# A change to a kernel

A Trainium2 kernel in raw Bass. Each change is traced through the code before it is run; then its result is given, and at the end why.

## The inputs

From the reference program:

~~~python
D_MODEL = 2048
BATCH = 1
SEQ = 512
DEPTH = 1
HEAD_DIM = 64
RWKV_WIDTH = 3 * D_MODEL // 8
POOL_WIDTH = D_MODEL // 4
SB_WIDTH = D_MODEL - RWKV_WIDTH - POOL_WIDTH
D_MIX = RWKV_WIDTH + POOL_WIDTH + SB_WIDTH
RWKV_HEADS = RWKV_WIDTH // HEAD_DIM
SB_HEADS = SB_WIDTH // HEAD_DIM
DECAY_RANK = 64
ICLR_RANK = 64
POOL_WINDOWS = (2, 4, 8, 16)
POOL_GROUPS = len(POOL_WINDOWS)
POOL_GROUP_WIDTH = POOL_WIDTH // POOL_GROUPS
SB_BLOCK = 128
RMS_EPS = 1e-6
GN_EPS = 64e-5
A_COLS = 4 * RWKV_WIDTH + DECAY_RANK + ICLR_RANK
B_COLS = 2 * POOL_WIDTH
C_COLS = 4 * SB_WIDTH
IN_COLS = A_COLS + B_COLS + C_COLS
_first_inputs = first_inputs
_narrow_inputs = first_inputs
DEPTH_2 = 2
CHUNK = 64
N_LEFT_CHUNKS = 8
BAND = (N_LEFT_CHUNKS + 1) * CHUNK
A_HEADS = 16
A_HEAD_DIM = 64
A_WIDTH = A_HEADS * A_HEAD_DIM
MAX_REL = 128
N_REL = 2 * MAX_REL + 1
S5_WIDTH = D_MODEL // 2
S5_GROUP = 16
S5_GROUPS = S5_WIDTH // S5_GROUP
S5_STATE = 64
DT_MIN = 0.001
DT_MAX = 0.1
EPS = 1e-6
def setup_inputs(seed=0):
    out = dict(first_inputs(seed))
    for name, value in second_inputs(seed + 1).items():
        if name != "x":
            out[name + "_2"] = value
    return out
def setup_inputs(seed=0):
    import zlib
    import numpy as np
    out = dict(_drawn_inputs(seed))
    spreads = {}
    factors = {'k_k': 7.946,
     'norm_even_g_2': 8.0,
     'w_in_even_2': 8.0,
     'rel_bias_2': 8.0,
     's5_lambda_re_2': 64.0,
     's5_lambda_im_2': 64.0,
     's5_log_dt_2': 64.0,
     's5_b_re_2': 64.0,
     's5_b_im_2': 64.0,
     's5_c_re_2': 64.0,
     's5_c_im_2': 64.0,
     's5_d_2': 8.0,
     'w_glu_2': 8.0,
     'b_glu_2': 30.462,
     'w_out_even_2': 8.0,
     'norm_odd_g_2': 8.0,
     'w_in_odd_2': 8.0,
     'b_forget_2': 8.0,
     'w_out_odd_2': 8.0}
    for name, (base, spread) in spreads.items():
        noise = np.random.default_rng([zlib.crc32(name.encode()), seed]).standard_normal(out[name].shape)
        drawn = base * np.exp(spread * noise) if base else spread * noise
        out[name] = __import__('jax').numpy.asarray(drawn.astype(out[name].dtype))
    for name, factor in factors.items():
        out[name] = (out[name] * factor).astype(out[name].dtype)
    return out
~~~

## The kernel

This version passes the check below. Parts that the changes do not touch are left out, as marked.

~~~python
from contextlib import ExitStack
import numpy as np
import concourse.bass as bass
from concourse import mybir
F32 = mybir.dt.float32
F32R = mybir.dt.float32r
I32 = mybir.dt.int32
ACT = mybir.ActivationFunctionType
ALU = mybir.AluOpType
AX = mybir.AxisListType
P = 128
T = 512
# ... lines 13 to 16 left out
RW_PAIRS, POOL_GROUPS, SB_PAIRS, EV_PAIRS, ODD_HEADS = 6, 4, 6, 8, 16
N_WDAD = 0
N_RWKV = 1
N_POOL = N_RWKV + 4 * RW_PAIRS
N_SB = N_POOL + 2 * POOL_GROUPS
# ... lines 22 to 39 left out
PRM_QN = PRM_POOL + POOL_GROUPS
# ... lines 41 to 118 left out
def build_program(nc, stream, x, params, consts, rel_bias, lora, pool_w, s5_b, s5_c, out):
    with ExitStack() as ctx:
# ... lines 121 to 147 left out
        evac_act = sem("evac_act")
# ... lines 149 to 183 left out
        def arrive(eng):
            eng.drain().then_inc(met, 1)
        def meet(eng, k):
            arrive(eng)
            eng.wait_ge(met, 3 * k)
# ... lines 189 to 209 left out
        def gemm(pe, n, par, free=None, act_ready=None, halves=(0, 1), outputs=1):
            for h in halves:
                if h == 0 or outputs == 2:
                    if free is not None:
                        pe.wait_ge(free[0], free[1] + (h if outputs == 2 else 0))
                bank = h if outputs == 2 else par
                slot = 2 * par + h
                pe.wait_ge(split_done, n * 2 + h + 1)
                for j in range(HK):
                    kt = j if outputs == 2 else HK * h + j
                    if act_ready is not None and (outputs == 1 or h == 0):
                        place = kt if len(act_ready) == 2 else act_ready[2].index(kt)
                        pe.wait_ge(act_ready[0], act_ready[1] + place + 1)
                    dst = ps[:, bank, :]
                    first = kt == 0
                    last = kt == (HK - 1 if outputs == 2 else KT - 1)
                    pe.matmul(dst, w_hi[:, slot, j, :], act_hi[:, kt, :], start=first, stop=False)
                    pe.matmul(dst, w_lo[:, slot, j, :], act_hi[:, kt, :], start=False, stop=False)
                    mm = pe.matmul(dst, w_hi[:, slot, j, :], act_lo[:, kt, :], start=False,
                                   stop=last)
                mm.then_inc(pe_half, 1)
# ... lines 231 to 266 left out
        def first_tensor(pe, n, norm):
# ... lines 268 to 292 left out
            arrive(pe)
            gemm(pe, n + 2, n % 2, free=(evac_dve, KT * norm), act_ready=(norm_lo, KT * norm, NORM_ORDER))
# ... lines 295 to 322 left out
        def out_tensor(pe, layer, n0, before):
            pe.wait_ge(evac_act, before)
            gemm_two(pe, n0, mix_lo, KT * layer, k0=EARLY[layer])
            with pe.Fori(1, KT // 2) as two:
                ft = two * 2
                for j in range(2):
                    gemm(pe, ft + (n0 + j), (n0 + j) % 2, free=(evac_dve, ft + (KT * layer + j - 1)))
# ... lines 330 to 361 left out
            def tile(ft, j, more=True):
                if more:
                    cast(act, ft * 2 + 2 * (n0 + j + 2), (2 * (n0 + j)) % 4)
                act.wait_ge(evac_dve, ft + (KT * layer + j + 1))
                square(act, layer + 1, ft + j, j)
                if not last_layer:
                    res_store(act, ft + j).then_inc(res_stored, 16)
                if more:
                    cast(act, ft * 2 + (2 * (n0 + j + 2) + 1), (2 * (n0 + j) + 1) % 4)
                if not last_layer and isinstance(ft, int) and ft + j < PLAIN:
                    plain_round(act, layer + 1, ft + j)
# ... lines 373 to 461 left out
        def evacuated(act, n, body):
            act.wait_ge(pe_half, n * 2 + 2)
            body().then_inc(evac_act, 1)
        def taken(act, n, par, body):
            cast(act, n * 2 + 4, (2 * par) % 4)
            act.wait_ge(pe_half, n * 2 + 2)
            body().then_inc(evac_act, 1)
            cast(act, n * 2 + 5, (2 * par + 1) % 4)
        x_in = mix[:, :].rearrange("p (b d) -> p b d", b=TB)
        x_n = slots(arena, 0, 16).rearrange("p (b d) -> p b d", b=TB)
        x_t = [slots(arena, 10 + ft) for ft in range(KT)]
        x_st = sb("x_st", [P, 3, TB])
        def gain(norm, ft):
            return prm[:, PRM_G + KT * norm + ft:PRM_G + KT * norm + ft + 1]
        def load_tensor(pe):
            pe.wait_ge(consts_loaded, 64)
            def turn(ft, src):
                for b in range(TB):
                    mm = pe.transpose(ps[:, 2 + ft % 4, b * P:(b + 1) * P], src[:, b, ft * P:(ft + 1) * P], ident[:])
                mm.then_inc(x_turned, 1)
            def scaled(ft):
                if ft % 4 == 0:
                    pe.wait_ge(x_scaled, 4 * (TB - 1) + ft // 4 + 1)
                if ft >= 4:
                    pe.wait_ge(norm_lo, ft - 3)
                turn(ft, x_n)
            for ft in range(4):
                scaled(ft)
            gemm_two(pe, N_WDAD, norm_lo, 0, between=lambda kt: scaled(kt + 4) if kt + 4 < KT else None)
            behind = Filler(pe, [(N_RWKV + 1, (N_RWKV + 1) % 2), (N_RWKV + 2, N_RWKV % 2)])
            for ft in range(KT):
                if ft >= 4:
                    pe.wait_ge(x_back, ft - 3)
                turn(ft, x_in)
                behind.steps(2)
        def load_vector(dve):
            for b in range(TB):
                dve.wait_ge(x_root, b + 1)
                nc.vector.reciprocal(x_st[:, 2, b:b + 1], x_st[:, 1, b:b + 1]).then_inc(x_rstd, 1)
                dve.wait_ge(x_rstd, b + 1)
                for c in range(4):
                    cols = slice(c * T, (c + 1) * T)
                    nc.vector.tensor_scalar(x_n[:, b, cols], x_in[:, b, cols], x_st[:, 2, b:b + 1], None,
                                            ALU.mult).then_inc(x_scaled, 1)
            for ft in range(KT):
                dve.wait_ge(norm_hi, ft + 1)
                nc.vector.scalar_tensor_tensor(
                    out=act_lo[:, ft, :], in0=ps[:, 2 + ft % 4, :], scalar=gain(0, ft),
                    in1=act_hi[:, ft, :].bitcast(F32), op0=ALU.mult, op1=ALU.subtract).then_inc(norm_lo, 1)
            for ft in range(KT):
                dve.wait_ge(x_turned, KT + ft + 1)
                nc.vector.tensor_copy(x_t[ft], ps[:, 2 + ft % 4, :]).then_inc(x_back, 1)
        def load_scalar(act):
            for b in range(TB):
                act.dma_start(x_in[:, b, :], x[b * P:(b + 1) * P, :]).then_inc(x_loaded[b], 16)
            act.wait_ge(eps_set, 1)
            cast(act, 0, 0)
            for b in range(TB):
                act.wait_ge(x_loaded[b], 16)
                nc.scalar.activation(slots(arena, 16, 4), x_in[:, b, :], ACT.Square,
                                     accum_out=x_st[:, 0, b:b + 1]).then_inc(x_sq, 1)
                act.wait_ge(x_sq, b + 1)
                nc.scalar.activation(x_st[:, 1, b:b + 1], x_st[:, 0, b:b + 1], ACT.Sqrt, bias=eps[:, 1:2],
                                     scale=1.0 / D).then_inc(x_root, 1)
            for m in (2, 1, 3):
                cast(act, m, m)
            act.wait_ge(consts_loaded, 64)
            for ft in range(KT):
                act.wait_ge(x_turned, ft + 1)
                nc.scalar.activation(act_hi[:, ft, :], ps[:, 2 + ft % 4, :], ACT.Copy,
                                     scale=gain(0, ft)).then_inc(norm_hi, 1)
        def load_store(act, q0):
            for q in range(q0, q0 + 2):
                act.wait_ge(x_back, 4 * q + 4)
                act.dma_start(residual[4 * q:4 * q + 4, :, :].rearrange("a p t -> p a t"),
                              slots(arena, 10 + 4 * q, 4).rearrange("p (a t) -> p a t", a=4)).then_inc(res_stored, 16)
        pl_raw, pl_gate = ([slots(arena, j) for j in two] for two in ((1, 13), (2, 14)))
        pl_w = slots(arena, 0).rearrange("p (g d) -> p g d", g=POOL_GROUPS)
        pl_inv = slots(arena, 3)[:, 0:POOL_GROUPS * 16].rearrange("p (g t) -> p g t", g=POOL_GROUPS)
        pl_sum = [slots(arena, 4), slots(arena, 5)]
        pl_in = slots(arena, 6)
# ... lines 543 to 551 stand in the diff
                if g >= 1:
                    pe.wait_ge(pl_mix, g)
                pe.matmul(ps[:, 2, :], pl_w[:, g, :], pl_in, start=True, stop=True).then_inc(pl_y, 1)
        def pool_scalar(act):
            act.dma_start(slots(arena, 28)[0:16, 0:257], rel_bias).then_inc(bias_ready, 16)
            for g in range(2, POOL_GROUPS):
                n = N_POOL + 2 * g
                act.wait_ge(pl_d, g - 1)
                taken(act, n, n % 2, lambda: nc.scalar.activation(pl_raw[g % 2], ps[:, n % 2, :], ACT.Copy))
                act.wait_ge(pl_mix, g - 1)
                n += 1
                taken(act, n, n % 2, lambda: nc.scalar.activation(pl_gate[g % 2], ps[:, n % 2, :], ACT.Silu))
            act.wait_ge(bias_ready, 18)
            act.dma_start(bias_rows, slots(arena, 27)[0:16, 0:384]).then_inc(bias_stored, 16)
            act.wait_ge(bias_stored, 16)
            casts_ahead(act, N_SB)
        def pool_vector(dve):
            rows, rel = slots(arena, 27)[0:16, 0:384], slots(arena, 28)[0:16, 0:257]
            dve.wait_ge(bias_ready, 16)
            nc.vector.memset(rows, 0.0).then_inc(bias_ready, 1)
            dve.wait_ge(bias_ready, 17)
            nc.vector.tensor_scalar(rows[:, 127:383], rel[:, 256:0:-1], rel[:, 256:257], None,
                                    ALU.subtract).then_inc(bias_ready, 1)
            order = Order(dve, pl_dve)
            dve.wait_ge(pl_const, 32)
            for g in range(POOL_GROUPS):
                window = 2 << g
                n = N_POOL + 2 * g
                dve.wait_ge(evac_act, n + 1)
                cur, shift, k = pl_raw[g % 2], 1, 0
                while shift < window:
                    nxt = pl_sum[k % 2]
                    order.done(nc.vector.tensor_copy(nxt[:, 0:shift], cur[:, 0:shift]))
                    order.then(nc.vector.tensor_tensor(nxt[:, shift:T], cur[:, shift:T],
                                                       cur[:, 0:T - shift], ALU.add))
                    cur, shift, k = nxt, 2 * shift, k + 1
                if g >= 1:
                    dve.wait_ge(pl_y, g)
                mean = pl_sum[k % 2]
                order.done(nc.vector.tensor_tensor(mean[:, 0:16], cur[:, 0:16], pl_inv[:, g, :], ALU.mult))
                order.then(nc.vector.tensor_scalar(mean[:, 16:T], cur[:, 16:T], 1.0 / window, None, ALU.mult))
                nc.vector.tensor_tensor(pl_in, mean, pl_raw[g % 2], ALU.subtract).then_inc(pl_d, 1)
                dve.wait_ge(pl_d, g + 1)
                dve.wait_ge(pl_y, g + 1)
                dve.wait_ge(evac_act, n + 2)
                nc.vector.scalar_tensor_tensor(
                    out=mix_tile(6 + g), in0=ps[:, 2, :], scalar=prm[:, PRM_POOL + g:PRM_POOL + g + 1],
                    in1=pl_gate[g % 2], op0=ALU.mult, op1=ALU.mult).then_inc(pl_mix, 1)
        sq_q, sq_k = slots(arena, 7), slots(arena, 8)
        sb_q, sb_k, sb_v, sb_gate = (slots(arena, i) for i in range(4))
        sb_qn, sb_kn, sb_vt = (slots(arena, i) for i in range(4, 7))
        sb_rt = [slots(arena, 9), slots(arena, 10)]
        ZW = 1280
        sb_m, sb_l_, sb_spt = ([slots(arena, i, 5)[:, h * ZW:(h + 1) * ZW] for h in range(2)] for i in (11, 16, 21))
        sb_wt = sb_l_
        sb_hi, sb_lo = ([slots(arena_r, i, 5)[:, h * ZW:(h + 1) * ZW] for h in range(2)] for i in (11, 16))
        sb_c = slots(arena, 26)
        c_valid, c_neg, c_ntri, c_nones = (sb_c[:, i * P:(i + 1) * P] for i in range(4))
        sb_tri = slots(arena_r, 27)[:, 0:2 * P]
        r_ntri, r_nones = sb_tri[:, 0:P], sb_tri[:, P:2 * P]
        sb_tri_set = sem("sb_tri_set")
        ZOFF = (0, 512, 1024, 896)
        zb = psf[:, 2 * T:2 * T + ZW]
        sb_z = [psf[:, (2 + 3 * h) * T:(2 + 3 * h) * T + ZW] for h in range(2)]
        sb_pe = Steps(sem("sb_pe"), "sumq sumk turn z0 z1 tri0 tri1 pv")
        sb_act = Steps(sem("sb_act"), "rootq rootk vn e0 l0 e1 h0 l1 h1 w0 w1 sqq sqk")
        sb_dve = Steps(sem("sb_dve"), "recq qn reck kn m0 n0 m1 n1 a0 va0 vb0 lo0 a1 va1 vb1 lo1 na0 nb0 na1 nb1 mix")
        def diag(view, which):
            if which == 0:
                return view[:, 0:1152].rearrange("p (a b) -> p a b", b=128)[:, 0:9:4, :]
            return view[:, 896:1024].rearrange("p (a b) -> p a b", a=1)
        class Filler:
            def __init__(self, pe, tiles, shift=0):
                self.pe, self.tiles, self.done, self.shift = pe, tiles, 0, shift
            def steps(self, count):
                for step in range(self.done, min(self.done + count, KT * len(self.tiles))):
                    (n, par), kt = self.tiles[step // KT], step % KT
                    h, j = kt // HK, kt % HK
                    if kt == 0:
                        self.pe.wait_ge(evac_act, n - (1 + self.shift))
                    if j == 0:
                        self.pe.wait_ge(split_done, n * 2 + (h + 1))
                    dst, slot = ps[:, par, :], 2 * par + h
                    self.pe.matmul(dst, w_hi[:, slot, j, :], act_hi[:, kt, :], start=kt == 0, stop=False)
                    self.pe.matmul(dst, w_lo[:, slot, j, :], act_hi[:, kt, :], start=False, stop=False)
                    mm = self.pe.matmul(dst, w_hi[:, slot, j, :], act_lo[:, kt, :], start=False, stop=kt == KT - 1)
# ... lines 638 to 642 left out
        def sb_tensor(pe):
            A, V, S = sb_act, sb_dve, sb_pe
            def unit(u, more):
# ... lines 646 to 657 left out
                pe.wait_ge(evac_act, n + 3)
# ... lines 659 to 672 left out
                if not more:
                    pe.wait_ge(evac_act, N_OUT1)
# ... lines 675 to 705 left out
        def sb_scalar(act):
# ... lines 707 to 718 left out
            def square(u, j):
                act.wait_ge(evac_act, u * 4 + (N_SB + j + 1))
# ... lines 721 to 772 left out
        def sb_vector(dve):
# ... lines 774 to 778 left out
            def unit(u):
# ... lines 780 to 807 left out
                dve.wait_ge(evac_act, u * 4 + (N_SB + 4))
# ... lines 809 to 878 left out
        def rwkv_tensor(pe):
            A, V, S = rw_act, rw_dve, rw_pe
            def unit(u, more):
# ... lines 882 to 884 left out
                def fill(count):
# ... lines 886 to 888 left out
                    for step in steps:
                        j, kt = step // KT, step % KT
                        tile, par = n + (4 + j), (N_RWKV + j) % 2
                        if kt == 0:
                            pe.wait_ge(evac_act, n + (3 + j))
# ... lines 894 to 1080 left out
            gemm(pe, N_RWKV + 3, (N_RWKV + 3) % 2, free=(evac_act, N_RWKV + 2))
# ... lines 1082 to 1087 left out
        def rwkv_scalar(act):
# ... lines 1089 to 1097 left out
            def unit(u, more):
# ... lines 1099 to 1103 left out
                def evac(j):
# ... lines 1105 to 1107 left out
                    nc.scalar.activation(dst, ps[:, par, :], fn).then_inc(evac_act, 1)
# ... lines 1109 to 1169 left out
                else:
                    act.dma_start(pl_w, pool_w.rearrange("g c d -> c g d")).then_inc(pl_const, 16)
                    act.dma_start(slots(arena, 3)[:, 0:POOL_GROUPS * 16],
                                  consts[:, C_INV:C_INV + POOL_GROUPS * 16]).then_inc(pl_const, 16)
# ... lines 1174 to 1206 left out
        def rwkv_vector(dve):
# ... lines 1208 to 1214 left out
            dve.wait_ge(evac_act, 1)
# ... lines 1216 to 1221 left out
            def shift(u, j):
# ... lines 1223 to 1228 left out
                dve.wait_ge(evac_act, u * 4 + (j + 2))
# ... lines 1230 to 1370 left out
        def attention_tensor(pe, at):
            A, V, S = at.act, at.dve, at.pe
            width = P // at.heads
            def unit(u, more):
                n = u * 4 + at.n0
                S.start(u)
                def fill(j):
                    if more:
                        gemm(pe, n + (4 + j), (at.n0 + j) % 2, free=(evac_act, n + (3 + j - at.shift)))
                def early(k0, k1):
                    if not more:
                        if k0 == 0:
                            pe.wait_ge(evac_act, N_OUT3 - at.shift)
                        gemm_two(pe, N_OUT3, mix_lo, KT * at.layer, k0=k0, k1=k1)
                A.wait_before(pe, u)
                pe.wait_ge(evac_act, n + (3 - at.shift))
# ... lines 1387 to 1422 left out
            for j in range(at.heads + 1, 4):
                gemm(pe, at.n0 + j, (at.n0 + j) % 2, free=(evac_act, at.n0 + j - 1 - at.shift))
# ... lines 1425 to 1488 left out
        def attention_vector(dve, at):
            A, V, S = at.act, at.dve, at.pe
            tt, ts = nc.vector.tensor_tensor, nc.vector.tensor_scalar
            def unit(u):
# ... lines 1493 to 1497 left out
                dve.wait_ge(evac_act, u * 4 + (at.n0 + 1 - at.shift))
                V.mark(nc.vector.tensor_copy(at_q, at_q_in), "qc")
                dve.wait_ge(evac_act, u * 4 + (at.n0 + 2 - at.shift))
# ... lines 1501 to 1521 left out
                dve.wait_ge(evac_act, u * 4 + (at.n0 + 4 - at.shift))
# ... lines 1523 to 1547 left out
        def even_tensor(pe):
            A, V, S = ev_act, ev_dve, ev_pe
            def unit(u, j, more):
                n = u * 2 + N_EVEN
                S.start(u)
                def half(tile, h):
                    if more:
                        gemm(pe, n + 2 + tile, (N_EVEN + tile) % 2, free=(evac_act, n + (tile + 1 - EV_LAST)),
# ... lines 1556 to 1579 left out
                if not more:
                    pe.wait_ge(evac_act, GLU_TAKEN)
                    gemm(pe, N_GLU, N_GLU % 2, outputs=2, act_ready=(glu_lo, 0))
# ... lines 1583 to 1595 left out
            def turn(u):
                pe.wait_ge(evac_act, u * 2 + (N_EVEN + 1 - EV_LAST))
# ... lines 1598 to 1665 left out
        def even_vector(dve):
            A, V, S = ev_act, ev_dve, ev_pe
            tt, ts = nc.vector.tensor_tensor, nc.vector.tensor_scalar
            def unit(u):
# ... lines 1670 to 1697 left out
                dve.wait_ge(evac_act, u * 2 + (N_EVEN + 2 - EV_LAST))
# ... lines 1699 to 1731 left out
        def forget_scalar(act):
            act.dma_start(at_cmask, consts[:, C_ODD:C_ODD + P]).then_inc(at_const, 16)
            act.wait_ge(first_summed, 3)
            nc.scalar.activation(fg_t[0], first_out[0][0:FR, :], ACT.Identity,
                                 bias=prm[0:FR, PRM_BF:PRM_BF + 1]).then_inc(evac_act, 1)
            act.wait_ge(first_summed, 4)
            nc.scalar.activation(at_q_in, first_out[1], ACT.Copy, scale=odd.scale).then_inc(evac_act, 1)
# ... lines 1739 to 1746 left out
        def forget_vector(dve):
            dve.wait_ge(at_const, 16)
            dve.wait_ge(evac_act, N_F + 1 - odd.shift)
# ... lines 1750 to 1807 left out
        def s5_tensor(pe):
# ... lines 1809 to 1859 left out
            def tile(i, par, more=True):
                S.start(i)
                n = i * 3 + N_ZB
                bank = (N_ZB + par) % 2
                fill = Filler(pe, [(n + j, (bank + j) % 2) for j in range(3)], 16)
                states_in(i, not (isinstance(i, int) and i == 0))
                fill.steps(27)
                direct(i, not (isinstance(i, int) and i == 0))
                states_out(i, par)
                fill.steps(10)
                if more:
                    form(i + 1, 1 - par)
                fill.rest()
                S.finish()
            for n in range(N_U + 3, N_U + S5_TILES):
                gemm(pe, n, n % 2, free=(evac_act, n - 17))
# ... lines 1876 to 1881 left out
            for n in (N_EVEN, N_EVEN + 1):
                gemm(pe, n, n % 2, free=(evac_act, n - 17))
        def s5_scalar(act):
# ... lines 1885 to 1890 left out
            def take_u(j):
                n = N_U + j
                if j < 2:
                    act.wait_ge(first_summed, j + 1)
                    nc.scalar.activation(mix_tile(8 + j), first_out[j], ACT.Copy).then_inc(evac_act, 1)
# ... lines 1896 to 1929 left out
            def spill(i, j, par):
# ... lines 1931 to 1942 left out
                act.wait_ge(evac_act, n - 15)
                act.dma_start(to.rearrange("a p t -> (a p) t"), place).then_inc(kept, 16)
            def tile(i, later, par, more=True):
                if later:
                    spill(i - 1, 2, 1 - par)
                spill(i, 0, par)
                if more:
                    tables(i + 1, 1 - par)
                if later:
                    act.wait_ge(s5_out, i)
                    gelu(i - 1)
                spill(i, 1, 1 - par)
                if more:
                    copy_in(i + 1, True)
                    matrices(i + 1)
# ... lines 1958 to 2178 left out
            def tile(i, par, more=True):
                rotate(i, par, not (isinstance(i, int) and i == 0))
                if more:
                    make(i + 1, 1 - par)
                output(i)
# ... lines 2184 to 2196 left out
        def glu_tensor(pe):
            for j in range(1, 4):
                n = N_GLU + j
                gemm(pe, n, n % 2, free=(evac_act, GLU_TAKEN + 2 * j - 1), outputs=2)
        def glu_scalar(act):
            act.dma_start(slots(arena, 0, 8).rearrange("p (j t) -> p j t", j=8),
                          gates.rearrange("j p t -> p j t")).then_inc(gate_loaded, 16)
            for o in range(8):
                n, h = N_GLU + o // 2, o % 2
                if h == 0:
                    cast(act, n * 2 + 4, (2 * n) % 4)
                act.wait_ge(pe_half, n * 2 + h + 1)
                if o >= 2:
                    act.wait_ge(glu_mul, o - 1)
                nc.scalar.activation(glu_sg[h], ps[:, h, :], ACT.Sigmoid,
                                     bias=prm[:, PRM_BGLU + o:PRM_BGLU + o + 1]).then_inc(evac_act, 1)
                if h == 1:
                    cast(act, n * 2 + 5, (2 * n + 1) % 4)
        def glu_vector(dve):
            dve.wait_ge(gate_loaded, 16)
            for o in range(8):
                dve.wait_ge(evac_act, GLU_TAKEN + o + 1)
                nc.vector.tensor_tensor(glu_sg[o % 2], glu_sg[o % 2], mix_tile(8 + o),
                                        ALU.mult).then_inc(glu_sgm, 1)
                dve.wait_ge(glu_sgm, o + 1)
                nc.vector.tensor_tensor(mix_tile(8 + o), glu_sg[o % 2], glu_gate[o],
                                        ALU.mult).then_inc(glu_mul, 1)
        glu_sgm = sem("glu_sgm")
        out_nat = slots(arena, 0, 16).rearrange("p (b d) -> p b d", b=TB)
        def result_tensor(pe):
            for ft in range(KT):
                pe.wait_ge(norm_t, 2 * KT + ft + 1)
                if ft >= 2:
                    pe.wait_ge(out_copied, ft - 1)
                for b in range(TB):
                    mm = pe.transpose(ps[:, 2 + ft % 2, b * P:(b + 1) * P],
                                      norm_in[ft % 4][:, b * P:(b + 1) * P], ident[:])
                mm.then_inc(out_turned, 1)
        def result_scalar(act):
            for ft in range(KT):
                act.wait_ge(out_turned, ft + 1)
                nc.scalar.activation(out_nat[:, :, ft * P:(ft + 1) * P], blocks(ps[:, 2 + ft % 2, :]),
                                     ACT.Copy).then_inc(out_copied, 1)
                if ft % 4 == 3:
                    cols = slice((ft - 3) * P, (ft + 1) * P)
                    act.wait_ge(out_copied, ft + 1)
                    act.dma_start(out[:, cols].rearrange("(b p) d -> p b d", p=P),
                                  out_nat[:, :, cols]).then_inc(out_stored, 16)
            act.wait_ge(out_stored, 16 * 4)
        @block.gpsimd
        def _(pool):
            for c, v in enumerate((64 * RMS_EPS, RMS_EPS, GN_EPS, 1.0, np.pi / 2)):
                last = nc.gpsimd.memset(eps[:, c:c + 1], float(v))
            last.then_inc(eps_set, 1)
            def rest(m, s, turn=None):
                pool.wait_ge(cast_done, m + 1 if turn is None else turn + 1)
                src = first_raw if isinstance(m, int) and m in (2, 3) else raw
                nc.gpsimd.tensor_tensor(w_lo[:, s, :, :], src[:, s % 2, :, :],
                                        w_hi[:, s, :, :].bitcast(F32), ALU.subtract).then_inc(split_done, 1)
            def rests(m0, m1):
                for m in range(m0, min(m1, -(-m0 // 4) * 4)):
                    rest(m, m % 4)
                with pool.Fori(-(-m0 // 4), m1 // 4) as i:
                    for s in range(4):
                        rest(i * 4 + s, s)
                for m in range(m1 // 4 * 4, m1):
                    rest(m, m % 4)
            for turn, m in enumerate((0, 2, 1, 3)):
                rest(m, m, turn)
            rests(4, 2 * (N_OUT1 + 2))
            mix_rest(pool, 0)
            rests(2 * (N_OUT1 + 2), 2 * (N_U + 2))
            s5_gpsimd(pool, rests)
            rests(2 * (N_EVEN + 2), 2 * (N_F + 2))
            rests(2 * (N_F + 2), 2 * (N_OUT3 + 2))
            mix_rest(pool, 2)
            rests(2 * (N_OUT3 + 2), 2 * N_TILES)
        @block.tensor
        def _(pe):
            load_tensor(pe)
# ... lines 2277 to 2283 stand in the diff
            s5_first_tensor(pe)
            pe.wait_ge(met, 3 * 4)
            s5_tensor(pe)
            meet(pe, 5)
            even_tensor(pe)
            meet(pe, 6)
            glu_tensor(pe)
            meet(pe, 7)
            out_tensor(pe, 1, N_OUT2, GLU_TAKEN + 8)
            forget_tensor(pe)
            pe.wait_ge(met, 3 * 8)
            attention_tensor(pe, odd)
            meet(pe, 9)
            out_tensor(pe, 2, N_OUT3, N_OUT3 - odd.shift)
            meet(pe, 10)
            result_tensor(pe)
        @block.scalar
        def _(act):
            load_scalar(act)
            taken(act, N_WDAD, 0, lambda: nc.scalar.activation(slots(arena, 29), ps[:, 0, :], ACT.Copy))
            rwkv_scalar(act)
            arrive(act)
            pool_scalar(act)
            meet(act, 2)
            sb_scalar(act)
            meet(act, 3)
            mix_round(act, (KT - 1,))
            out_scalar(act, 0, N_OUT1)
            norm_scalar(act, 1)
            meet(act, 4)
            s5_scalar(act)
            meet(act, 5)
            bias_scalar(act)
            even_scalar(act)
            meet(act, 6)
            glu_scalar(act)
            meet(act, 7)
            mix_split_scalar(act, 1)
            out_scalar(act, 1, N_OUT2)
            norm_scalar(act, 2)
            meet(act, 8)
            forget_scalar(act)
            attention_scalar(act, odd)
            meet(act, 9)
            mix_round(act, (KT - 1,))
            out_scalar(act, 2, N_OUT3)
            norm_scalar(act, 3)
            meet(act, 10)
            result_scalar(act)
        @block.vector
        def _(dve):
            dve.wait_ge(consts_loaded, 64)
            load_vector(dve)
            rwkv_vector(dve)
            arrive(dve)
            pool_vector(dve)
            meet(dve, 2)
            sb_vector(dve)
            meet(dve, 3)
            out_vector(dve, 0, N_OUT1)
            norm_vector(dve, 1)
            meet(dve, 4)
            s5_vector(dve)
            meet(dve, 5)
            bias_vector(dve)
            even_vector(dve)
            meet(dve, 6)
            glu_vector(dve)
            meet(dve, 7)
            mix_split_vector(dve, 1)
            out_vector(dve, 1, N_OUT2)
            norm_vector(dve, 2)
            meet(dve, 8)
            forget_vector(dve)
            attention_vector(dve, odd)
            meet(dve, 9)
            out_vector(dve, 2, N_OUT3)
            meet(dve, 10)
            norm_vector(dve, 3)
def weight_tile(w, cols):
# ... lines 2364 to 2366 left out
def weight_stream(i):
# ... lines 2368 to 2370 left out
    tiles += [weight_tile(w1, 3200 + T * j + P * g) for g in range(POOL_GROUPS) for j in range(2)]
# ... lines 2372 to 2421 left out
~~~

## The check

Each version is built for the chip and then run in the instruction-level simulator with its race detector on. The run must end, and the outputs must be finite and agree with the reference within bounds. A version can fail by a data race, a semaphore race, a deadlock, NaN or inf, wrong values, a read of memory that it has not written, or a refusal by the build. The simulator fills memory that was never written with NaN and refuses most reads of bytes that still belong to an earlier tile.

## Change 1, to the kernel above

~~~diff
--- before.py
+++ after.py
@@ -543,9 +543,8 @@
         pl_out = slots(arena, 7)
         def pool_tensor(pe):
             for g in range(POOL_GROUPS):
-                if g < POOL_GROUPS - 1:
-                    for n in range(N_POOL + 2 * g + 4, N_POOL + 2 * g + 6):
-                        gemm(pe, n, n % 2, free=(evac_act, n - 1))
+                n = N_POOL + g + 4
+                gemm(pe, n, n % 2, free=(evac_act, n - 1))
                 if g == 0:
                     pe.wait_ge(pl_const, 32)
                 pe.wait_ge(pl_d, g + 1)
@@ -2277,7 +2276,7 @@
             rwkv_tensor(pe)
             arrive(pe)
             pool_tensor(pe)
-            meet(pe, 2)
+            arrive(pe)
             sb_tensor(pe)
             meet(pe, 3)
             out_tensor(pe, 0, N_OUT1, N_OUT1)
~~~

### Trace

1. The diff, in order.
 - Hunk 1, `pool_tensor`: two gemms on each of g = 0..2 become one gemm on each of g = 0..3, with `n = N_POOL + g + 4`. It touches PSUM banks 0 and 1 (`n % 2`), the weight slots, `pe_half`, and waits on `split_done` and `evac_act`.
 - Hunk 2, tensor block: `meet(pe, 2)` becomes `arrive(pe)`. The increment of `met` stays and the wait `met >= 6` on the tensor queue goes.

2. Constants. `N_POOL = N_RWKV + 4 * RW_PAIRS` is 1 + 24 = 25. `N_SB = N_POOL + 2 * POOL_GROUPS` is 33. Pool tiles are 25..32, and the first stick-breaking unit takes tiles 33..36.

3. Tiles issued before the change: g = 0 gives 29 and 30, g = 1 gives 31 and 32, g = 2 gives 33 and 34, g = 3 none. After it: 29, 30, 31, 32 on g = 0, 1, 2, 3. Tiles 25..28 come from the last rwkv unit: with u = 5, n = 21 and `tile = n + (4 + j)` is 25..28. So tiles 33 and 34 leave `pool_tensor`.

4. Does the pool phase itself still run? For g = 0, gemm 29 waits `evac_act >= 28`, which rwkv's evacuations supply through tile 27. For g = 1, gemm 30 waits for 29, tile 28 evacuated. The scalar queue, with `pl_d >= 1`, takes tile 29 at `pe_half >= 60` and raises `evac_act` to 30. For g = 2, gemm 31 waits for 30. Vector at g = 2 needs `evac_act >= 30`, then 31 for the gate. The gate is tile 30, taken after `pl_mix >= 1` and `pe_half >= 62`; both arrive.

5. Last trip, g = 3: gemm 32 waits `evac_act >= 31`, met by tile 30. Vector needs 32, which is tile 31, taken after `pl_d >= 2` and `pe_half >= 64`. The tensor queue has issued 31, so this comes. The gate needs 33, which is tile 32, after `pl_mix >= 2` and `pe_half >= 66`. No cycle arises inside the groups, and bank reuse holds because each gemm n waits for tile n - 2 to be evacuated.

6. Counts at the end of `pool_tensor`: each tile increments `pe_half` twice, so tiles 0..32 leave it at 66. `evac_act` reaches 33 and no more. In the earlier version `pe_half` was 70 here.

7. Could `sb_tensor` issue 33 and 34 itself? Its start, lines 646 to 657, is not printed, and the diff leaves it alone. `pe_half` is a plain count, and the printed helpers `evacuated` and `taken` use `n * 2 + 2`. The earlier code, which passes, already issued 33 and 34 in the pool. A second issue in `sb_tensor` would have put every later count four too high, so a consumer could run before its tile. The unchanged function therefore continues from tile 35.

8. What does the scalar queue need next? Taking tile 33, by the printed helpers `evacuated` and `taken`, waits `pe_half >= 33 * 2 + 2 = 68`. The count is 66. `sb_tensor`'s printed `pe.wait_ge(evac_act, n + 3)` for the first unit is 36 with n = 33; vector's printed `u * 4 + (N_SB + 4)` is 37.

9. Could tiles 35 and 36 on the tensor queue supply the missing count? By the pattern of the other gemms in this kernel, tile 35 is free at `evac_act >= 34`, meaning that tile 33 in the same bank is out. That needs `pe_half >= 68`, which needs the tensor queue to go on. The queue waits at 34 against 33, and scalar waits at 68 against 66. The hidden line could differ, yet the four missing increments would still leave later waits short.

10. The second hunk: is the removed wait a race before that point? It ordered `sb_tensor` after scalar's and vector's arrivals; vector's last read of PSUM bank 2 is the g = 3 `scalar_tensor_tensor`. The Trainium skill names an access by two engines to the same bank and quadrant at once a collision. Any printed sb tensor work sits behind `evac_act >= 36`, which cannot be reached, so the removed wait is not exercised by a printed line. `met` still gets its increment from each engine, so scalar and vector pass 6.

11. Weighing: the missing gemms 33 and 34 are certain on every schedule. A bank 2 conflict would need an unseen early write. The forecast is that pool finishes and the stick-breaking phase then stalls, tensor on `evac_act` and scalar on `pe_half`.

Verdict before the run: it deadlocks (chance of passing: 5 in 100).

### Result

The version deadlocked.

~~~text
DeadlockException: Deadlock detected!
simulate(): machine quiescent with 7 timeline(s) still parked — deadlock:
  Core 0: ACT waits for PE, PE waits for ACT.
  The program has branches, so an instruction said to be still to come may never run.
  Core 0: ACT is stuck at I-11144 (Activation, kernel.py:458): pe_half (Sem106) is 66 and must be >= 67. PE I-5322 (Matmult, kernel.py:636) would add 1, but comes 26 instructions after I-5295, where PE is stuck; 141 more instructions would add to it.
  Core 0: PE is stuck at I-5295 (EventSemaphore, just before kernel.py:634): evac_act (Sem107) is 33 and must be >= 34. ACT I-11158 (Activation, kernel.py:715) would add 1, but comes 9 instructions after I-11144, where ACT is stuck; 70 more instructions would add to it.
  Core 0: PL is stuck at I-117 (TensorTensor, kernel.py:2253): cast_done (Sem104) is 70 and must be >= 71. ACT I-11144 (Activation, kernel.py:458) would add 1, but ACT is stuck at it; 197 more instructions would add to it.
  Core 0: DVE is stuck at I-14439 (EventSemaphore, just before kernel.py:785): met (Sem134) is 5 and must be >= 6. ACT I-11154 (Drain, just before kernel.py:761) would add 1, but comes 7 instructions after I-11144, where ACT is stuck; 24 more instructions would add to it.
  Core 0: SP is stuck at I-16400 (FusedRegOps, just before kernel.py:192): split_done (Sem105) is 70 and must be >= 71. PL I-109 (TensorTensor, kernel.py:2253) adds 1 on each pass of its loop, and PL is stuck in that loop at I-117; 95 more instructions would add to it.
~~~

## Trying a fix

Steps 7 and 9 found this: tiles 33 and 34 are never issued. ACT lacks `pe_half` 67, the first half of tile 33, and PE lacks `evac_act` 34, its evacuation. The repair issues both gemms after the pool loop, before PE's arrival.

~~~diff
--- before.py
+++ after.py
@@ -552,4 +552,6 @@
                     pe.wait_ge(pl_mix, g)
                 pe.matmul(ps[:, 2, :], pl_w[:, g, :], pl_in, start=True, stop=True).then_inc(pl_y, 1)
+            for n in (N_SB, N_SB + 1):
+                gemm(pe, n, n % 2, free=(evac_act, n - 1))
         def pool_scalar(act):
             act.dma_start(slots(arena, 28)[0:16, 0:257], rel_bias).then_inc(bias_ready, 16)
~~~

The two gemms wait for `evac_act` 32 and 33, which tiles 31 and 32 supply, and raise `pe_half` to 70. `arrive(pe)` may stay: PE's stop at `evac_act` 34 likely precedes its other stick-breaking work, and scalar likely evacuates tile 33 only past `met` 6, so vector's last bank 2 read is ordered. The risk is an unprinted earlier write to bank 2 in `sb_tensor`; it seems small. Chance of passing: 91 in 100.

The patched version passed the check.

The version passed, so the run confirms that the two gemms supply the missing counts and that `arrive(pe)` can stand beside them; it was not run on a chip. The patch cures the fault and keeps both hunks: one gemm on each trip, and no wait at `met`. Tiles 33 and 34 now follow the whole loop on PE, though scalar and vector may still be working on its last trip then. What the forecast says of `sb_tensor` before the stop at 34 rests on left-out lines, and the pass does not show that order.

## Why change 1 failed

The rule is the code's own semaphore arithmetic: each tile adds two to `pe_half`, and every later wait is an absolute count taken from the tile number, so each tile has to be issued once, by someone. Before the change the trip at g = 2 issued tiles 33 and 34, ahead of the casts and of `Filler`, which starts at tile 35.

ACT's stuck instruction is a cast, since it would raise `cast_done`. It is cast 70, the first half of tile 35, and likely the first in `casts_ahead(act, N_SB)`, because `taken` on tile 32 ends with cast 69.

A chip would hang as well: the Trainium skill's page on debugging hangs lists unsatisfiable semaphore waits as a cause (not run).

The trace in hindsight. Steps 3 and 6 decided it: tiles 33 and 34 are gone, leaving `pe_half` 66 and `evac_act` 33, as the message shows. Step 9's guess of 34 for tile 35 holds.

False: step 9, "scalar waits at 68 against 66", which takes step 8's wait for tile 33 as the next one; the next wait is 67, at a cast. Step 10, "scalar and vector pass 6": `met` stops at 5, with ACT before its drain. Step 10, "sits behind `evac_act >= 36`": PE is parked in `Filler` at 34. Step 11, "pool finishes": ACT has not reached its arrival there.

Steps 7 and 9 rested on left-out lines of `sb_tensor`; the result settles that its filler begins at tile 35. The wait dropped by `arrive(pe)` is absent in the patched version too, which ran without a race report.

To carry over. When a change moves prefetched gemm tiles between phases, list the tile numbers issued before and after, and check that the final `pe_half` count meets the next cast's wait and that every tile the next filler's `evac_act` wait counts has been issued.
